# A change to a kernel

A Trainium2 kernel in raw Bass. Each change is traced through the code before it is run; then its result is given, and at the end why.

## The inputs

From the reference program:

~~~python
D_MODEL = 1024
BATCH = 1
SEQ = 512
DEPTH = 2
HEAD_DIM = 64
Q_BLOCK = 128
EPS = 1e-6
NEG_INF = -1e30
A_HEADS = 8
A_PATTERNS = ((128, 1), (512, 4), (2048, 16))
B_HEADS = 4
B_DK = 64
B_DV = 128
B_GATE_RANK = 16
B_GATE_TAU = 16.0
B_CHUNK = 64
C_HEADS = 8
C_KV_HEADS = 2
C_WINDOW = 128
D_HEADS = 8
D_Q_RANK = 384
D_KV_RANK = 256
D_NOPE = 64
D_ROPE = 32
D_V = 64
ROPE_BASE = 10000.0
D_FF = -(-8 * D_MODEL // (3 * 256)) * 256
L0_IN_SIZES = (A_HEADS * HEAD_DIM, A_HEADS * HEAD_DIM, A_HEADS * HEAD_DIM,
               B_HEADS * B_DK, B_HEADS * B_DK, B_HEADS * B_DV, B_HEADS * B_DV, B_GATE_RANK)
L0_IN = sum(L0_IN_SIZES)
L0_MIX = A_HEADS * HEAD_DIM + B_HEADS * B_DV
L1_IN_SIZES = (C_HEADS * HEAD_DIM, C_KV_HEADS * HEAD_DIM, C_KV_HEADS * HEAD_DIM,
               D_Q_RANK, D_KV_RANK, D_ROPE)
L1_IN = sum(L1_IN_SIZES)
L1_MIX = C_HEADS * HEAD_DIM + D_HEADS * D_V
N_EVEN = (DEPTH + 1) // 2
N_ODD = DEPTH // 2
GRID_W = 64
CTX_LEN = 256
N_MIXERS = 2
def setup_inputs(seed=0):
    out = dict(first_inputs(seed))
    for name, value in second_inputs(seed + 1).items():
        if name != "x":
            out[name + "_2"] = value
    return out
def setup_inputs(seed=0):
    import zlib
    import numpy as np
    out = dict(_drawn_inputs(seed))
    spreads = {}
    factors = {'norm_ffn_post': 3.097,
     'gla_norm': 3.304,
     'mla_q_norm': 8.0,
     'mla_kv_norm': 7.469,
     'ctx_2': 2.899,
     'c_ctx_2': 3.631,
     'norm1_g_2': 2.757,
     'norm2_g_2': 3.103,
     'ga_b_in_2': 8.0,
     'ga_ln_g_2': 8.0,
     'ga_ln_b_2': 8.0,
     'ga_b_s_2': 5.233,
     'ga_b_out_2': 8.0,
     'rw_w1_2': 8.0,
     'rw_w2_2': 8.0,
     'rw_a0_2': 3.274,
     'rw_a1_2': 6.447,
     'rw_a2_2': 6.36,
     'rw_k_k_2': 172.128,
     'rw_k_a_2': 2.945,
     'rw_ln_g_2': 6.78,
     'rw_ln_b_2': 62.059,
     'moe_b_grp_2': 8.0,
     'moe_b_exp_2': 8.0,
     'swa_sinks': 24.155}
    for name, (base, spread) in spreads.items():
        noise = np.random.default_rng([zlib.crc32(name.encode()), seed]).standard_normal(out[name].shape)
        drawn = base * np.exp(spread * noise) if base else spread * noise
        out[name] = jnp.asarray(drawn.astype(out[name].dtype))
    for name, factor in factors.items():
        out[name] = (out[name] * factor).astype(out[name].dtype)
    return out
~~~

## The kernel

This version passes the check below. Parts that the changes do not touch are left out, as marked.

~~~python
import math
from contextlib import ExitStack
import numpy as np
import concourse.bass as bass
from concourse import mybir
F32 = mybir.dt.float32
F32R = mybir.dt.float32r
I32 = mybir.dt.int32
ACT = mybir.ActivationFunctionType
ALU = mybir.AluOpType
AX = mybir.AxisListType
P = 128
D = 1024
SEQ = 512
CTX = 256
ALL = SEQ + CTX
KD = D // P
NT = SEQ // P
NA = ALL // P
BANK = 512
EPS = 1e-6
class Stage:
# ... lines 23 to 29 left out
    def sb(self, name, shape, dt=F32):
        return self.stack.enter_context(self.nc.sbuf_tensor(f"{self.name}_{name}", shape, dt))
    def ps(self, name, shape, dt=F32):
        return self.stack.enter_context(self.nc.psum_tensor(f"{self.name}_{name}", shape, dt))
# ... lines 34 to 65 left out
def project(nc, name, hT, n_tok, jobs, const=None, parts=None, mix=None):
# ... lines 67 to 187 left out
        self.tiles = [mem.enter_context(nc.sbuf_tensor(f"{name}_w{b}", [P, width], F32, **sides)) for b in range(ring)]
# ... lines 189 to 192 left out
def project_split(nc, name, S, idle, hT, n_tok, jobs, parts=None, aside=None, fetch=None, shift=None, ring=4, ahead=None, stored=None):
    RAW = len(ahead.tiles) if ahead else ring
    with Stage(nc, name) as st:
        KT = jobs[0]["w"].shape[0] // P
        w = ahead.tiles if ahead else [st.sb(f"w{b}", [P, BANK]) for b in range(RAW)]
        w_hi, w_lo = ([st.sb(f"w_{n}{u}", [P, BANK], F32R) for u in range(2)] for n in ("hi", "lo"))
        x_hi, x_lo = ([st.sb(f"x_{n}{u}", [P, hT.shape[2]], F32R) for u in range(2)] for n in ("hi", "lo"))
# ... lines 200 to 356 left out
        ps = ps[:, 0:columns or ps.shape[1]]
# ... lines 358 to 361 left out
def norm_transpose(nc, name, S, tiles, hT, cols=None, rows=None, h_dram=None, scaled=True, lo=None):
    T = len(tiles)
# ... lines 364 to 515 left out
def even_mixer(nc, name, S, qka, qkb, vrt, gT, bias, wg, brow, tri, normt, hT, following):
# ... lines 517 to 523 left out
    with Stage(nc, name) as st:
# ... lines 525 to 530 left out
        cum, mid, last = st.sb("cum", [P, SEQ]), st.sb("mid", [P, SEQ]), st.sb("last", [P, SEQ])
# ... lines 532 to 559 left out
        with st.block() as block:
# ... lines 561 to 715 left out
            def _(dve):
# ... lines 717 to 724 left out
                def invert(n):
                    dve.wait_ge(exp_ready, 2 * n + 2)
                    nc.vector.reciprocal(rden[:, n, :], den[:, n, :]).then_inc(den_turned, 1)
# ... lines 728 to 736 left out
                invert(0)
                dve.wait_ge(z_biased, 2)
                nc.vector.tensor_scalar(low[:], z[:], 0.0, 1.0 / 16, ALU.min, ALU.mult).then_inc(low_made, 1)
                for m in range(SLOTS):
# ... lines 741 to 746 left out
                    if u == 0 and x + 1 < UNITS:
                        invert(x + 1)
# ... lines 749 to 817 left out
class FirstUnit:
    def __init__(self, nc, name, mem, w_gate_up):
        self.nc, self.source = nc, w_gate_up[0:1].rearrange("a p g k f -> (a p) g k f")
        self.w = mem.enter_context(nc.sbuf_tensor(name + "_w", [P, 2, KD, P], F32, side="right"))
        self.hi, self.lo = (mem.enter_context(nc.sbuf_tensor(f"{name}_w_{n}0", [P, 2, KD, P], F32R, side="right")) for n in ("hi", "lo"))
# ... lines 823 to 825 left out
    def split_high(self, act):
        act.wait_ge(self.loaded, 16)
        for g in range(2):
            self.nc.scalar.activation(self.hi[:, g], self.w[:, g], ACT.Copy).then_inc(self.hi_made, 1)
    def split_low(self, pool):
        for g in range(2):
            pool.wait_ge(self.hi_made, g + 1)
            self.nc.gpsimd.tensor_tensor(self.lo[:, g], self.w[:, g], self.hi[:, g], ALU.subtract)
def swiglu_up(nc, name, S, first, h_hi, h_lo, w_gate_up, guT, ada_w, ada_b, gcol, cols, mods, rows, rows_stored, spare, following):
# ... lines 835 to 842 left out
    with Stage(nc, name) as st:
        w = first.w
        w_hi, w_lo = [first.hi, st.sb("w_hi1", [P, 2, KD, P], F32R)], [first.lo, st.sb("w_lo1", [P, 2, KD, P], F32R)]
        sg = [st.sb(f"gate{u}", [P, SEQ]) for u in range(2)]
        acc = st.sb("ada", [P, 2, AC])
        acc_hi, acc_lo = (st.sb(f"ada_{n}", [P, 2, AC], F32R) for n in ("hi", "lo"))
# ... lines 849 to 862 left out
        AHEAD = 2
        with st.block() as block:
# ... lines 865 to 908 left out
            def _(pe):
                pe.sem_inc(up_ready, AHEAD)
                def unit(s, u):
                    pe.wait_ge(multiplied, s - 1 + AHEAD)
# ... lines 913 to 952 left out
            def _(act):
                act.sem_inc(hi_made, 2)
                def split(s, u):
                    act.wait_ge(loaded, 16 * s + 16)
                    act.wait_ge(up_ready, s - 1 + AHEAD)
                    for g in range(2):
                        nc.scalar.activation(w_hi[u][:, g], w[:, g], ACT.Copy).then_inc(hi_made, 1)
                def gate(s, u):
                    act.wait_ge(gate_ready, s + 1)
                    act.wait_ge(multiplied, s - 1 + AHEAD)
# ... lines 963 to 986 left out
            def _(dve):
                dve.sem_inc(multiplied, AHEAD)
# ... lines 989 to 1012 left out
                def multiply(s, u):
                    dve.wait_ge(gated, s + 1)
                    dve.wait_ge(up_ready, s + 1 + AHEAD)
# ... lines 1016 to 1053 left out
def odd_mixer(nc, name, S, qkc, vq, kvr, w_uq, w_ukv, bias, sink_rows, causal, ropeF, ropeT, q_gain, kv_gain, hT, following):
# ... lines 1055 to 1059 left out
    TURN, KPE, QN, KN, X0, X1, V = range(7)
# ... lines 1061 to 1064 left out
    with Stage(nc, name) as st:
# ... lines 1066 to 1101 left out
        with st.block() as block:
# ... lines 1103 to 1238 left out
            def _(dve):
# ... lines 1240 to 1251 left out
                def invert(n):
                    dve.wait_ge(exp_ready, 2 * n + 2)
                    nc.vector.reciprocal(rden[:, n, :], den[:, n, :]).then_inc(den_turned, 1)
# ... lines 1255 to 1261 left out
                invert(0)
                for m in range(SLOTS):
# ... lines 1264 to 1270 left out
                    if u == 0 and x + 1 < UNITS:
                        invert(x + 1)
# ... lines 1273 to 1331 left out
def project_bridge(nc, name, S, hT, w, post_row, x_tiles, dest=None, gain_row=None, lo=None, first=None, late=None, cols=None, ctx=(), ctx_rows=None, ahead=None, following=None):
# ... lines 1333 to 1335 left out
    T = len(x_tiles)
    with Stage(nc, name) as st:
        raw = ahead.tiles if ahead else [st.sb(f"w{b}", [P, D]) for b in range(RAW)]
        w_hi, w_lo = ([st.sb(f"w_{n}{u}", [P, D], F32R) for u in range(RING)] for n in ("hi", "lo"))
        x_hi, x_lo = ([st.sb(f"x_{n}{u}", [P, SEQ], F32R) for u in range(RING)] for n in ("hi", "lo"))
# ... lines 1341 to 1361 left out
        def place(x, t, h):
            return x[:, 4 * h:4 * h + 4, t * P:(t + 1) * P]
        with st.block() as block:
# ... lines 1365 to 1442 left out
            def _(act):
                squares, rsteps, squares2, rsteps2 = Chain(act, squared), Chain(act, rstd_step), Chain(act, squared2), Chain(act, rstd2_step)
                def move(t):
                    for h in range(2) if lo is not None else (0,):
                        act.wait_ge(turned, 2 * t + h + 1)
                        if cols is None:
                            nc.scalar.activation(place(dest, t, h), turned_bank(t, h), ACT.Copy).then_inc(act_moved, 1)
                        else:
                            move_columns(t, cols, t * P).then_inc(act_moved, 1)
# ... lines 1452 to 1476 left out
                for t in range(T):
# ... lines 1478 to 1486 left out
                    if t:
                        move(t - 1)
# ... lines 1489 to 1496 left out
                if dest is not None:
                    move(T - 1)
            @block.vector
            def _(dve):
                gains = Chain(dve, gained)
                def move(t):
                    for h in range(2) if lo is not None else (1,):
                        if lo is not None:
                            dve.wait_ge(act_moved, 2 * t + h + 1)
                            nc.vector.tensor_tensor(place(lo, t, h), turned_bank(t, h), place(dest, t, h), ALU.subtract).then_inc(dve_moved, 1)
                        else:
                            dve.wait_ge(turned, 2 * t + h + 1)
                            if cols is None:
                                nc.vector.tensor_copy(place(dest, t, h), turned_bank(t, h)).then_inc(dve_moved, 1)
                            else:
                                move_columns(t, cols, t * P).then_inc(dve_moved, 1)
# ... lines 1513 to 1529 left out
                for t in range(T):
# ... lines 1531 to 1538 left out
                    if t:
                        move(t - 1)
# ... lines 1541 to 1549 left out
                if dest is not None:
                    move(T - 1)
# ... lines 1552 to 1554 left out
def start(nc, name, S, early, later, cond, x_tiles, x_rows, hT, gain, following):
    T = len(x_tiles)
    with Stage(nc, name) as st:
# ... lines 1558 to 1563 left out
        with st.block() as block:
# ... lines 1565 to 1573 left out
            def _(act):
# ... lines 1575 to 1582 left out
                def invert(t):
                    act.wait_ge(x_loaded[t], 16)
                    steps.step(nc.scalar.activation(junk[:], x_tiles[t], ACT.Square, accum_out=ss[:, t:t + 1]))
                    steps.step(nc.scalar.activation(ln_ms[:, t:t + 1], ss[:, t:t + 1], ACT.Ln, scale=1.0 / D, bias=S.eps6[:, 0:1]))
                    nc.scalar.activation(rstd[:, t:t + 1], ln_ms[:, t:t + 1], ACT.Exp, scale=-0.5).then_inc(rstd_made, 1)
                def move(t):
                    act.wait_ge(turned, 2 * t + 1)
                    for d in range(4):
                        nc.scalar.activation(hT[:, d, t * P:(t + 1) * P], banks[2 * t][:, d, :], ACT.Identity, scale=gain[:, d:d + 1])
                invert(0)
                for t in range(T):
                    if t + 1 < T:
                        invert(t + 1)
                    move(t)
            @block.vector
            def _(dve):
# ... lines 1599 to 1601 left out
                def move(t):
                    dve.wait_ge(turned, 2 * t + 2)
                    for d in range(4):
                        nc.vector.tensor_scalar(hT[:, 4 + d, t * P:(t + 1) * P], banks[2 * t + 1][:, d, :], gain[:, 4 + d:5 + d], None, ALU.mult)
                normal(0)
                for t in range(T):
                    if t + 1 < T:
                        normal(t + 1)
                    move(t)
# ... lines 1611 to 1620 left out
def first_block(nc, S, a, x_tiles, c_tiles, hT_all, mods, first_rows, after):
    hT = hT_all[:, :, 0:SEQ]
    c = {}
    at = 0
# ... lines 1625 to 1628 left out
    with ExitStack() as mem:
        def sb(n, shape):
            return mem.enter_context(nc.sbuf_tensor(n, shape, F32))
# ... lines 1632 to 1649 left out
    with ExitStack() as mem:
        with mo_memory, ExitStack() as pair:
            hi, lo = (pair.enter_context(nc.sbuf_tensor(f"f0_h_{n}", [P, KD, SEQ], F32R, side="right")) for n in ("hi", "lo"))
            first = FirstUnit(nc, "f0u", pair, a["ffn_w_gate_up"][0])
            project_bridge(nc, "mo0", S, hT, a["ab_w_out"], a["norm_mix_post"][0], x_tiles, hi, a["norm_ffn_pre"][0], lo, first=first, ahead=mo_rows)
# ... lines 1655 to 1657 left out
            swiglu_up(nc, "f0u", S, first, hi, lo, a["ffn_w_gate_up"][0], guT, a["ada_w_2"][0], a["ada_b_2"][0],
# ... lines 1659 to 1663 left out
    with ExitStack() as mem:
        def sb(n, shape):
            return mem.enter_context(nc.sbuf_tensor(n, shape, F32))
# ... lines 1667 to 1684 left out
    with ExitStack() as mem:
        with mo_memory, ExitStack() as pair:
            hi, lo = (pair.enter_context(nc.sbuf_tensor(f"f1_h_{n}", [P, KD, SEQ], F32R, side="right")) for n in ("hi", "lo"))
            first = FirstUnit(nc, "f1u", pair, a["ffn_w_gate_up"][1])
            project_bridge(nc, "mo1", S, hT, a["cd_w_out"], a["norm_mix_post"][1], x_tiles, hi, a["norm_ffn_pre"][1], lo, first=first, ahead=mo_rows)
# ... lines 1690 to 1692 left out
            swiglu_up(nc, "f1u", S, first, hi, lo, a["ffn_w_gate_up"][1], guT, a["ada_w_2"][1], a["ada_b_2"][1],
                      S.rw_norm1, S.mod_cols[1], mods[1], rows, rows_stored, hT, down_rows)
        S.gmi_memory, S.gmi_rows = after, RowsAhead(nc, "gmi_rows", after, a["ga_w_in_2"][:, 0:BANK], 3, "right")
# ... lines 1696 to 1723 left out
E_GROUPS, E_PER, N_EXP, HID = 4, 8, 32, 512
# ... lines 1725 to 1729 left out
def gate_project(nc, name, S, uT, v, stats, ln_cols, ws, offset, ws_loaded, w_out, tiles, streams, gate_rows, R, H):
    gain, shift = ln_cols
    T, G = len(tiles), 3
# ... lines 1733 to 1738 left out
    with Stage(nc, name) as st:
        raw = [st.sb(f"w{b}", [P, BANK]) for b in range(RAW)]
        w_hi, w_lo = ([st.sb(f"w_{n}{u}", [P, D], F32R) for u in range(RING)] for n in ("hi", "lo"))
        x_hi, x_lo = ([st.sb(f"x_{n}{u}", [P, W], F32R) for u in range(RING)] for n in ("hi", "lo"))
# ... lines 1743 to 1775 left out
        with st.block() as block:
# ... lines 1777 to 1901 left out
            def _(act):
# ... lines 1903 to 1907 left out
                def invert(t):
                    act.wait_ge(residual_made, t + 1)
                    squares.step(nc.scalar.activation(xn[t], tiles[t], ACT.Square, accum_out=ss[:, t:t + 1]))
                    squares.step(nc.scalar.activation(ln_ms[:, t:t + 1], ss[:, t:t + 1], ACT.Ln, scale=1.0 / D, bias=S.eps6[:, 0:1]))
                    nc.scalar.activation(rstd[:, t:t + 1], ln_ms[:, t:t + 1], ACT.Exp, scale=-0.5).then_inc(rstd_made, 1)
                def move(t, h, bank):
                    act.wait_ge(turned, 2 * t + h + 1)
                    if h == 0 and 0 < t < G:
                        act.wait_ge(logit_done, t)
                    nc.scalar.activation(xT_of(t)[:, 4 * h:4 * h + 4, :], bank[:].rearrange("p (d n) -> p d n", d=4), ACT.Copy).then_inc(copied, 1)
# ... lines 1918 to 1925 left out
                for s in range(N):
# ... lines 1927 to 1935 left out
                    for t in range(G):
                        if s == KT + 2 + 4 * t:
                            invert(t)
                        if s == KT + 5 + 4 * t:
                            move(t, 0, banks[TURN])
                        if s == KT + 6 + 4 * t:
                            move(t, 1, banks[TURN])
                invert(G)
                for t in range(G, T):
                    if t + 1 < T:
                        invert(t + 1)
                    for h in range(2):
                        move(t, h, banks[2 * (t - G) + h])
# ... lines 1949 to 2036 left out
def route(nc, name, S, H, T, spill_pairs, prefill):
# ... lines 2038 to 2040 left out
    with Stage(nc, name) as st:
# ... lines 2042 to 2045 left out
        rank4, rank8, before, tokens, evens, steps_of, base, spill = (H.consts[n] for n in ("rank4", "rank8", "before", "tokens", "evens", "steps", "base", "spill"))
# ... lines 2047 to 2053 left out
        diff, ediff, den, share = sb("diff", [P, T]), sb("ediff", [P, T]), sb("den", [P, T]), sb("share", [P, T])
        E = [sb(f"E{n}", [P, T, 4, 8]) for n in range(2)]
        both, ahead = sb("both", [P, T, N_EXP]), sb("ahead", [P, T + 1, N_EXP])
        over = sb("over", [P, N_EXP, M])
        counts, blocks, ends, starts = sb("counts", [P, N_EXP]), sb("blocks", [P, N_EXP]), sb("ends", [P, N_EXP]), sb("starts", [P, N_EXP])
        place, late, picked = sb("place", [P, T, N_EXP]), sb("late", [P, T, N_EXP]), sb("picked", [P, T, N_EXP])
# ... lines 2060 to 2076 left out
        with st.block() as block:
# ... lines 2078 to 2083 left out
            def _(pool):
# ... lines 2085 to 2087 left out
                for n in range(2):
                    for w in range(H.streams):
                        of = slice(0, min(NT, T)) if w == 0 else slice(NT, T)
                        width = of.stop - of.start
                        share = weight[:, n, of].rearrange("p (t o) -> p t o", o=1).broadcast_to([P, width, n_pairs])
                        nc.gpsimd.tensor_tensor(in_slot[:, n, of, 1 + w], in_pair[:, n, of], share, ALU.mult).then_inc(shares_made, 1)
# ... lines 2094 to 2113 left out
            def _(dve):
# ... lines 2115 to 2164 left out
                c.mark(V.tensor_tensor(place[:], p_pos[:], table_row(base[:], N_EXP), ALU.add))
                c.step(V.scalar_tensor_tensor(out=late[:], in0=p_pos[:], scalar=float(UNIT), in1=table_row(starts[:], N_EXP), op0=ALU.is_ge, op1=ALU.mult))
                c.step(V.tensor_tensor(place[:], place[:], late[:], ALU.add))
                for n in range(2):
                    c.step(V.tensor_tensor(picked[:], place[:], E[n][:].rearrange("p t g e -> p t (g e)"), ALU.mult))
# ... lines 2170 to 2206 left out
        at = 0
# ... lines 2208 to 2245 left out
    T = len(tiles)
# ... lines 2247 to 2318 left out
class LastShares:
    def __init__(self, nc, name, mem, T):
        def sb(n, shape, dt):
            return mem.enter_context(nc.sbuf_tensor(f"{name}_{n}", shape, dt))
        self.place = sb("place", [P, T * P], F32R)
        self.hi, self.lo = sb("y_hi", [P, D], F32R), sb("y_lo", [P, D], F32R)
SHARES = {4: (0, 2, 2, 1, 2, 1), 6: (1, 3, 3, 2, 2, 1)}
def experts_run(nc, name, S, spill_pairs, H, w_gu, w_d, tiles, gate_rows, token_row, spare, last, ring, slot_loaded, late, last_row, ahead):
    KH = HID // P
    GU = KD // 2
    T, G = len(tiles), len(gate_rows)
# ... lines 2330 to 2337 left out
    with Stage(nc, name) as st:
# ... lines 2339 to 2357 left out
        y_scaled, y_hi_made, y_lo_made, scattered, shares_added = (st.sem(n) for n in ("y_scaled", "y_hi_made", "y_lo_made", "scattered", "shares_added"))
# ... lines 2359 to 2365 left out
        def share_of(k):
            return k % T, cols[k // T], k // T
        with st.block() as block:
# ... lines 2369 to 2422 left out
            def _(pe):
# ... lines 2424 to 2430 left out
                def scatter(i, point):
                    for k in range(first_share[point], first_share[point + 1]):
                        t, c, h = share_of(k)
                        if k == 0:
                            pe.wait_ge(place_made, i + 1)
                            pe.wait_ge(y_scaled, 2 * i + 2)
                        if t == 0:
                            pe.wait_ge(y_lo_made, 2 * i + h + 1)
                        if 3 <= k < ASIDE:
                            pe.wait_ge(shares_added, B * i + B + k - 2)
                        at = slice(t * P, (t + 1) * P)
                        nc.tensor.matmul(share_bank(k)[:], last.place[:, at], last.hi[:, c], start=True, stop=False)
                        nc.tensor.matmul(share_bank(k)[:], last.place[:, at], last.lo[:, c], start=False, stop=True).then_inc(scattered, 1)
                def weights(s, half, second):
                    place = ahead.of(s, half) if second else None
                    return ring[:, s, half] if place is None else place[0]
# ... lines 2447 to 2455 left out
                def pair(i, first=False, second=False):
# ... lines 2457 to 2459 left out
                    if not first:
                        pe.wait_ge(shares_added, B * i + B)
                    for s in range(GU):
# ... lines 2463 to 2470 left out
                        if s < GU - 1 and not first:
                            scatter(i, s)
                    pe.wait_ge(gathered, 16 * i + 32)
                    turn_x()
                    if not first:
                        scatter(i, GU - 1)
                        scatter(i, GU)
# ... lines 2478 to 2481 left out
                    if not first:
                        scatter(i, GU + 1)
                    pe.wait_ge(a_copied, i + 1)
                    if not first:
                        pe.wait_ge(shares_added, B * i + B + ASIDE)
# ... lines 2487 to 2495 left out
                pe.sem_inc(scattered, B)
# ... lines 2497 to 2506 left out
            def _(act):
                spilled = spilled_pairs(act)
                def copy_x():
                    nc.scalar.activation(xT[:, 0:4, :], p_x[0][:], ACT.Copy).then_inc(x_copied[0], 1)
                def pair(i):
                    act.wait_ge(slot_used, RING * i + GU)
                    act.wait_ge(gated, i + 1)
                    nc.scalar.activation(sg[:], p_g[:], ACT.Silu).then_inc(silu_ready, 1)
                    act.wait_ge(a_turned, i + 1)
                    nc.scalar.activation(aT[:], p_a[:], ACT.Copy).then_inc(a_copied, 1)
                    act.wait_ge(x_turned, 2 * i + 3)
                    copy_x()
                    for h, c in enumerate(cols):
                        act.wait_ge(y_scaled, 2 * i + h + 3)
                        nc.scalar.activation(last.hi[:, c], yg[:, c], ACT.Copy).then_inc(y_hi_made, 1)
                act.wait_ge(x_turned, 1)
                copy_x()
                with act.Fori(0, BASE_PAIRS) as i:
                    pair(i)
                with act.Fori(0, spill_pairs) as j:
                    with act.If(j < spilled):
                        pair(j + BASE_PAIRS)
            @block.vector
            def _(dve):
                V = nc.vector
                spilled = spilled_pairs(dve)
                def copy_x():
                    V.tensor_copy(xT[:, 4:8, :], p_x[1][:]).then_inc(x_copied[1], 1)
                def add_shares(i, point):
                    for k in range(first_share[point], first_share[point + 1]):
                        t, c, _ = share_of(k)
                        dve.wait_ge(scattered, B * i + k + 1)
                        V.tensor_tensor(tiles[t][:, c], tiles[t][:, c], share_bank(k)[:], ALU.add).then_inc(shares_added, 1)
                def next_rows(i):
                    V.tensor_copy(rows[:], H.table[:, bass.ds(i + 1, 1)]).then_inc(rows_ready, 1)
                def pair(i, first=False):
                    next_rows(i)
                    if not first:
                        dve.wait_ge(shares_added, B * i + B)
                        for s in range(GU - 1):
                            add_shares(i, s)
                    dve.wait_ge(silu_ready, i + 1)
                    dve.wait_ge(slot_used, RING * i + GU)
                    V.tensor_tensor(act_in[:], sg[:], p_u[:], ALU.mult).then_inc(gated, 1)
                    if not first:
                        add_shares(i, GU - 1)
                        add_shares(i, GU)
                        add_shares(i, GU + 1)
                    dve.wait_ge(x_turned, 2 * i + 4)
                    copy_x()
                    if first:
                        dve.wait_ge(rows_loaded, 16 * n_rows)
                    V.tensor_copy(here[:], H.slots[:, :, bass.ds(i, 1)]).then_inc(here_read, 1)
                    dve.wait_ge(here_read, i + 1)
                    V.tensor_scalar(last.place[:], iota, here[:, 0, :], None, ALU.is_equal).then_inc(place_made, 1)
                    ins = V.tensor_scalar(grow, gates[0], here[:, 1, :], None, ALU.mult)
                    if G > 1:
                        ins.then_inc(grow_step, 1)
                        dve.wait_ge(grow_step, i + 1)
                        ins = V.scalar_tensor_tensor(out=grow, in0=gates[1], scalar=here[:, 2, :], in1=grow, op0=ALU.mult, op1=ALU.add)
                    ins.then_inc(grow_made, 1)
                    dve.wait_ge(grow_made, i + 1)
                    dve.wait_ge(slot_used, RING * i + RING)
                    for h, c in enumerate(cols):
                        V.tensor_tensor(yg[:, c], p_y[h][:], grow[:, c], ALU.mult).then_inc(y_scaled, 1)
                    for h, c in enumerate(cols):
                        dve.wait_ge(y_scaled, 2 * i + h + 3)
                        dve.wait_ge(y_hi_made, 2 * i + h + 1)
                        V.tensor_tensor(last.lo[:, c], yg[:, c], last.hi[:, c], ALU.subtract).then_inc(y_lo_made, 1)
                dve.sem_inc(gated, 1)
                dve.sem_inc(shares_added, 2 * B)
                dve.sem_inc(place_made, 1)
                dve.sem_inc(y_lo_made, 2)
                dve.sem_inc(y_scaled, 2)
                dve.wait_ge(x_turned, 2)
                copy_x()
                pair(0, first=True)
                with dve.Fori(1, BASE_PAIRS) as i:
                    pair(i)
                with dve.Fori(0, spill_pairs) as j:
                    with dve.If(j < spilled):
# ... lines 2588 to 2604 stand in the diff
            @block.sync
            def _(sp):
                if following:
                    following.load(sp)
                if hT is None:
                    for t in range(T):
                        sp.wait_ge(scaled, t + 1)
                        sp.dma_start(out[t * P:(t + 1) * P, :], tiles[t][0]).then_inc(stored, 16)
                    sp.wait_ge(stored, 16 * T)
            @block.scalar
            def _(act):
                steps = Chain(act, act_step)
                def invert(t):
                    act.wait_ge(shares_added, 2 * t + 2)
                    steps.step(nc.scalar.activation(junk[:], tiles[t][0], ACT.Square, accum_out=ss[:, t:t + 1]))
                    steps.step(nc.scalar.activation(ln_ms[:, t:t + 1], ss[:, t:t + 1], ACT.Ln, scale=1.0 / D, bias=S.eps6[:, 0:1]))
                    nc.scalar.activation(rstd[:, t:t + 1], ln_ms[:, t:t + 1], ACT.Exp, scale=-0.5).then_inc(rstd_made, 1)
# ... lines 2622 to 2644 stand in the diff
                    if hT is None:
                        V.scalar_tensor_tensor(out=tiles[t][0], in0=tiles[t][0], scalar=rstd[:, t:t + 1], in1=gain, op0=ALU.mult, op1=ALU.mult).then_inc(scaled, 1)
                    else:
                        if t >= 2:
                            dve.wait_ge(turned, t - 1)
                        V.tensor_scalar(diag[t % 2][:], S.ident[:], rstd[:, t:t + 1], None, ALU.mult).then_inc(diagonal_made, 1)
# ... lines 2651 to 2677 stand in the diff
                        pe.wait_ge(act_moved, t - TURNS + 1)
                        pe.wait_ge(dve_moved, t - TURNS + 1)
                    for d in range(KD):
# ... lines 2681 to 2691 stand in the diff
            "before": (i[:, None] < i[None, :]).astype(np.float32),
            "evens": np.tile(np.arange(0, 2 * max(SPILL_PAIRS), 2, dtype=np.float32), (P, 1)),
            "unit_steps": np.tile(np.arange(UNIT, 2 * NA * UNIT, UNIT, dtype=np.float32), (P, 1)),
            "unit_base": np.tile(np.arange(0, N_EXP * UNIT, UNIT, dtype=np.float32), (P, 1)),
            "unit_spill": np.tile(UNIT * (N_EXP - 1 - np.arange(N_EXP, dtype=np.float32)), (P, 1)),
            "token_row": np.arange(NA * P, dtype=np.float32),
            "token_ids": (np.arange(NA)[None, :] * P + i[:, None]).astype(np.float32)}
SECOND_COLS = (("norm1_g_2", 2 * KD), ("ga_b_in_2_u", W_GMLP // P), ("ga_ln_g_2", GROUPS), ("ga_ln_b_2", GROUPS))
class Routing:
    def __init__(self, nc, name, mem, a, T, streams, spill_pairs):
        def sb(n, shape, dt=F32):
            return mem.enter_context(nc.sbuf_tensor(f"{name}_{n}", shape, dt))
        n_pairs = BASE_PAIRS + spill_pairs
        self.h = dram(nc, name + "_h", [T * P, D])
        self.h_stored = nc.alloc_semaphore(name + "_h_stored")
        self.weight = sb("weight", [P, 2, T])
        self.streams = streams
        self.slots = sb("slots", [P, 1 + streams, n_pairs])
        self.consts, self.loads = {}, []
        for n, (w, src, dt) in route_consts(a, T, spill_pairs).items():
            self.consts[n] = sb(n, [P, w], dt)
            self.loads.append((self.consts[n][:], src))
        self.table, self.rows, self.spilled = sb("table", [P, n_pairs + 1], I32), sb("first_rows", [P, 1], I32), sb("spilled", [1, 2 * spill_pairs + 1], I32)
        self.logits = sb("logits", [P, T, 36])
EARLY_SLOTS = (5, 4)
class ExtraSlots:
    def __init__(self, places, loaded):
        self.places, self.loaded = places, loaded
    def of(self, s, half):
        for n, (slot, side, tile) in enumerate(self.places):
            if (slot, side) == (s, half):
                return tile, self.loaded[n]
        return None
def moe(nc, name, S, a, layer, streams, R, H, sum_sq, gate_rows, spare, finish, last_row=None):
    tiles = [(t, w) for ts, w in streams for t in ts]
    T = len(tiles)
    spill_pairs = SPILL_PAIRS[layer]
    assert 2 * spill_pairs >= 2 * T * P // UNIT - 1
    w_gu, w_d = a["moe_w_gu_2"][layer], a["moe_w_down_2"][layer]
    slot_loaded = S.ring_sems[layer]
    GU = KD // 2
    with ExitStack() as shares:
        last = LastShares(nc, name + "_last", shares, T)
        with nc.sbuf_tensor(f"{name}_ring", [P, RING, 2, 2, D], F32) as ring, nc.sbuf_tensor(f"{name}_extra", [P, 2, 2, D], F32) as extra:
            first = [(ring[:, s, half], slot_source(s, half, w_gu, w_d), slot_loaded[s]) for s in range(RING) for half in range(2)]
            ahead = ExtraSlots([(0, 0, extra[:, 0]), (0, 1, extra[:, 1]), (1, 0, spare[-1].rearrange("p (k f) -> p k f", k=2))], [nc.alloc_semaphore(f"{name}_extra_loaded{n}") for n in range(3)])
            second = [(dst, slot_source(s, 2 + half, w_gu, w_d), done) for (s, half, dst), done in zip(ahead.places, ahead.loaded)]
            early, late = first[0:2 * EARLY_SLOTS[layer]], first[2 * EARLY_SLOTS[layer]:] + second
            with ExitStack() as mem:
                if sum_sq is not None:
                    xn = [mem.enter_context(nc.sbuf_tensor(f"{name}_xn{t}", [P, D], F32)) for t in range(T)]
                    moe_front(nc, name + "f", S, [t for t, _ in tiles], [w for _, w in tiles], R, sum_sq, xn, H.h, H.h_stored, H.logits, H.loads, early)
                    early = []
                route(nc, name + "r", S, H, T, spill_pairs, early)
            S.gathered = S.pool_sems[layer][0]
            experts_run(nc, name + "e", S, spill_pairs, H, w_gu, w_d, [t for t, _ in tiles], gate_rows, a["token_row"][0:T * P], spare, last, ring, slot_loaded, late, last_row, ahead)
        finish(last)
class MixerTables:
    def __init__(self, tables, late, late_loaded, step, added):
        self.tables, self.late, self.late_loaded, self.step, self.added = tables, late, late_loaded, step, added
    def load(self, sp, t):
        self.tables.load(sp, t)
        if t == self.step:
            sp.wait_ge(self.added, NA)
            sp.dma_start(*self.late).then_inc(self.late_loaded, 16)
    def loaded(self, sp):
        self.tables.loaded(sp)
        sp.wait_ge(self.late_loaded, 16)
def gmlp(nc, S, a, x_tiles, c_tiles, hT, mods, R, H):
    tiles = x_tiles + c_tiles
    with ExitStack() as mem:
        def sb(n, shape):
            return mem.enter_context(nc.sbuf_tensor("gm_" + n, shape, F32))
        uT, v = sb("uT", [P, GROUPS, ALL]), sb("v", [P, NA, W_GMLP])
        stats = sb("stats", [P, NA, W_GMLP // BANK, 6])
        gate_rows = [mods[w, 2 * D:3 * D].partition_broadcast(P) for w in range(2)]
        ws, offset = sb("w_s", [P, GROUPS, P]), sb("offset", [P, GROUPS, P])
        bias_u = S.second_cols[:, 2 * KD:2 * KD + W_GMLP // P]
        with ExitStack() as mem2:
            brow = mem2.enter_context(nc.sbuf_tensor("gm_brow", [P, W_GMLP], F32))
# ... lines 2772 to 2818 left out
    S.rp_memory = ExitStack()
    S.rp_rows = RowsAhead(nc, "rp2_rows", S.rp_memory, a["rw_wk_2"][:, 0:BANK], 4, "right")
# ... lines 2821 to 2850 left out
HEADS, HK = 16, 64
# ... lines 2852 to 2859 left out
        self.nc, self.hT, self.xx = nc, hT, xx
    def shift(self, steps, k):
        hT, xx, C, V = self.hT, self.xx, CTX, self.nc.vector
# ... lines 2863 to 2891 left out
class FirstHead:
    def __init__(self, nc, name, mem, a, kF, rF, sgF, aF):
        def sb(n, shape):
            return mem.enter_context(nc.sbuf_tensor(f"{name}_{n}", shape, F32, side="right"))
# ... lines 2896 to 2910 left out
def rwkv_scan(nc, name, S, a, kF, rF, sgF, aF, vS, y, bonus_rows, wo, last, ahead_of):
# ... lines 2912 to 2924 left out
    with Stage(nc, name) as st:
# ... lines 2926 to 2944 left out
        T = sb("T", [P, STEPS, CH])
# ... lines 2946 to 2953 left out
        bank = [st.ps(f"bank{n}", [P, BANK]) for n in range(8)]
# ... lines 2955 to 2969 left out
        lo, hi = slice(0, HK), slice(HK, P)
# ... lines 2971 to 2988 left out
        with st.block() as block:
            @block.sync
            def _(sp):
# ... lines 2992 to 2994 left out
                def load_v(h):
                    for z, rows in ((0, lo), (1, hi)):
# ... lines 2997 to 3148 left out
            def _(dve):
# ... lines 3150 to 3217 left out
                def body(h, walk, ahead):
# ... lines 3219 to 3254 left out
                    def add_bonus():
                        dve.wait_ge(v_loaded[u], (h // 2) * 32 + 32)
                        dve.wait_ge(s["bon_read"], h + 1)
                        for rows, v in ((lo, vs[u][lo, CSTEPS::2, :]), (hi, vs[u][hi, CSTEPS:, :][:, ::-1, :][:, 1::2, :])):
# ... lines 3259 to 3291 left out
            def _(pe):
                def mmul(out, lhsT, rhs, start=True, stop=True):
                    for r in (lo, hi):
                        mm = nc.tensor.matmul(out[r], lhsT[r], rhs[r], start=start, stop=stop, skip_group_check=True)
                    return mm
                def side(n):
                    return (lo, hi)[n % 2]
                def to_rows(i, lhsT, rhs, start=False, stop=False):
                    for r, n in ((lo, i), (hi, lat - 1 - i)):
                        mm = nc.tensor.matmul(y_psum[side(n), n // 2 * HK:n // 2 * HK + HK], lhsT[r], rhs[r], start=start, stop=stop, skip_group_check=True)
                    return mm
                def turned(out, src, diagonal):
                    for r in (lo, hi):
# ... lines 3305 to 3349 left out
                def body(h, walk, ahead):
# ... lines 3351 to 3359 left out
                    def bonus(crossed):
# ... lines 3361 to 3368 left out
                        for m in range(NT):
                            for r, n in ((lo, 2 * m + crossed), (hi, 2 * m + 1 - crossed)):
# ... lines 3371 to 3471 left out
        at = 0
# ... lines 3473 to 3486 left out
def walk_finish(nc, name, S, a, walk, y, bonus, gate, wo, x_tiles, mods, R, H):
    halves = [slice(0, BANK), slice(BANK, D)]
    lat = SEQ // CH
    lo, hi = slice(0, HK), slice(HK, P)
    EARLY = D - P
    early, last = slice(0, EARLY), slice(EARLY, D)
    NE, LAST = EARLY // HK, HEADS - 1
    K7 = NT
    TURNS = [(0, 0), (0, 1), (1, 0), (1, 1), (2, 0), (2, 1), (K7, 0), (3, 0), (3, 1)]
    with Stage(nc, name) as st:
        gain, row = st.sb("gain", [P, D]), st.sb("row", [P, D])
        g = [st.sb(f"gate{u}", [P, EARLY]) for u in range(2)]
        w_hi, w_lo = ([st.sb(f"w_{n}{k}", [P, D], F32R) for k in range(KD)] for n in ("hi", "lo"))
# ... lines 3500 to 3505 left out
        x_hi, x_lo = ([st.sb(f"x_{n}{u}", [P, KD - 1, P], F32R) for u in range(2)] for n in ("hi", "lo"))
        x7_hi, x7_lo = (st.sb(f"x7_{n}", [P, NT, P], F32R) for n in ("hi", "lo"))
        sq_last = squares_of[0][:, 0:NT * P].rearrange("p (t c) -> p t c", c=P)
        g_last = x7_hi[:].bitcast(F32)
        bank = [st.ps(f"bank{n}", [P, BANK]) for n in range(8)]
# ... lines 3511 to 3536 left out
        def order(t, h):
            return TURNS.index((t, h)) + 1
        with st.block() as block:
# ... lines 3540 to 3566 left out
            def _(pe):
                def mmul(out, lhsT, rhs, start=True, stop=True):
                    for r in (lo, hi):
                        mm = nc.tensor.matmul(out[r], lhsT[r], rhs[r], start=start, stop=stop, skip_group_check=True)
                    return mm
                def to_rows(i, lhsT, rhs, start=False, stop=False):
                    for r, n in ((lo, i), (hi, lat - 1 - i)):
                        mm = nc.tensor.matmul(y_psum[(lo, hi)[n % 2], n // 2 * HK:n // 2 * HK + HK], lhsT[r], rhs[r], start=start, stop=stop, skip_group_check=True)
# ... lines 3575 to 3685 left out
            def _(act):
# ... lines 3687 to 3702 left out
                def invert(t):
                    u = t % 2
                    act.wait_ge(var_made, t + 1)
                    A(ln_var[u][:], var[u][:], ACT.Ln, scale=1.0 / HK, bias=S.eps[:, 2:3]).then_inc(ln_made, 1)
                    act.wait_ge(ln_made, t + 1)
                    A(rstd[u][:], ln_var[u][:], ACT.Exp, scale=-0.5).then_inc(rstd_made, 1)
# ... lines 3709 to 3735 left out
                ASIDE = {1: (square, 0), 2: (square, 1), 3: (invert, 0), 8: (square, 2), 9: (invert, 1)}
# ... lines 3737 to 3754 left out
                invert(2)
# ... lines 3756 to 3759 left out
                invert(3)
# ... lines 3761 to 3869 left out
        self.tiles = {n: memory.enter_context(nc.sbuf_tensor(f"rg_first_{n}", [P, KD, w], F32)) for n, w in (("w", P), ("a", P), ("g", self.RANK))}
        self.tiles_loaded = nc.alloc_semaphore("rg_first_loaded")
        self.sources = {"w": a["rw_w1_2"], "a": a["rw_a1_2"], "g": a["rw_g1_2"]}
        self.at = at
# ... lines 3874 to 3879 left out
def rwkv_gates(nc, name, S, a, hT, xx, c, sgF, aF, gate, ahead, pending, first_head, keys_stored, lent):
# ... lines 3881 to 3885 left out
    with Stage(nc, name) as st:
# ... lines 3887 to 3901 left out
        lo, hi = slice(0, HK), slice(HK, P)
# ... lines 3903 to 3909 left out
        with st.block() as block:
# ... lines 3911 to 3984 left out
            def _(pe):
# ... lines 3986 to 4004 left out
                for s, (kind, d, z) in enumerate(slots):
# ... lines 4006 to 4018 left out
                    elif z == 0:
                        free(s)
                        free(s + 1)
                        for o in (slice(0, CTX), slice(CTX, ALL)):
                            for u, r in enumerate((lo, hi)):
# ... lines 4024 to 4028 left out
def rwkv(nc, S, a, x_tiles, c_tiles, hT, mods, mem, take_rows):
    c = {}
    at = 0
# ... lines 4032 to 4037 left out
    wo = [dram(nc, f"rw_wo_{n}", [D, D]) for n in ("hi", "lo")]
# ... lines 4039 to 4123 left out
def network(nc, a, out):
    Stage.zeroed = []
    S = Shared()
    with ExitStack() as mem:
        def sb(n, shape):
            return mem.enter_context(nc.sbuf_tensor(n, shape, F32))
        S.ring_sems = [[nc.alloc_semaphore(f"slot_loaded{l}{n}") for n in range(RING)] for l in range(2)]
        S.pool_sems = [[nc.alloc_semaphore(f"pool_dma{l}{n}") for n in range(1)] for l in range(2)]
        S.ident, S.ones, S.eps = sb("identity", [P, P]), sb("ones", [P, P]), sb("epsilons", [P, 4])
        S.eps6 = S.eps[:, 0:1]
        S.first_cols, S.second_cols, S.rw_cols = sb("first_columns", [P, 37]), sb("second_columns", [P, 64]), sb("rwkv_columns", [P, 88])
        mod_cols = sb("mod_columns", [P, 2, 4, KD])
        S.mod_cols = [[(mod_cols[:, l, 0], mod_cols[:, l, 1]), (mod_cols[:, l, 2], mod_cols[:, l, 3])] for l in range(2)]
        S.cond = sb("condition", [P, KD, 2])
        S.rw_norm1 = S.rw_cols[:, 10 * KD:11 * KD]
# ... lines 4139 to 4143 left out
        def take_hT():
            taken.append(1)
            return hT_mem.enter_context(nc.sbuf_tensor(f"hT{len(taken)}", [P, KD, ALL], F32))
        def take(n, shape):
            return hT_mem.enter_context(nc.sbuf_tensor(n, shape, F32))
        hT = take_hT()
        S.take, S.take_hT, S.free_hT = take, take_hT, hT_mem.close
# ... lines 4151 to 4159 left out
        S.xc = xc
# ... lines 4161 to 4179 left out
~~~

## The check

Each version is built for the chip and then run in the instruction-level simulator with its race detector on. The run must end, and the outputs must be finite and agree with the reference within bounds. A version can fail by a data race, a semaphore race, a deadlock, NaN or inf, wrong values, a read of memory that it has not written, or a refusal by the build. The simulator fills memory that was never written with NaN and refuses most reads of bytes that still belong to an earlier tile. The race detector takes semaphore waits and drains, with what follows from them, as order. Queue order serves between TensorE's matmuls and transposes, except in the row-tile case below; on another engine it does not order a compute instruction's write after an earlier compute instruction's read, whatever the distance. It also counts as data races, when nothing orders them, two engines on one PSUM bank and 32-partition quadrant, reads included; two matmuls from different row tiles of one tiling mode into one bank and quadrant; and two Pool instructions in which different Q7 cores both read or both write the same 16 partitions, the cores being counted from each operand's start partition. A wait on an engine's compute instruction covers its earlier compute instructions. Most reads of SBUF or PSUM bytes last written under another tensor's name are refused, padding included.

## Change 1, to the kernel above

~~~diff
--- before.py
+++ after.py
@@ -2588,17 +2588,20 @@
                         pair(j + BASE_PAIRS)
 def finish_norm(nc, name, S, tiles, last, hT=None, gain=None, out=None, following=None):
     T = len(tiles)
-    TURNS = 3
+    TURNS, AHEAD = 2, 2
+    BY_ACT = 3
     cols = (slice(0, BANK), slice(BANK, D))
     with Stage(nc, name) as st:
         junk = st.sb("squares", [P, D])
         diag = [st.sb(f"rstd_diagonal{u}", [P, P]) for u in range(2)]
         ss, ln_ms, rstd = st.sb("sum_sq", [P, T]), st.sb("ln_ms", [P, T]), st.sb("rstd", [P, T])
-        share = [st.ps(f"share{u}", [P, BANK]) for u in range(2)]
+        share = [st.ps(f"share{u}", [P, BANK]) for u in range(2 * AHEAD)]
         banks = [st.ps(f"bank{b}", [P, 4, P]) for b in range(2 * TURNS)]
         scattered, shares_added = st.sem("scattered"), st.sem("shares_added")
         act_step, rstd_made, diagonal_made, turned, act_moved, dve_moved = (st.sem(n) for n in ("act_step", "rstd_made", "diagonal_made", "turned", "act_moved", "dve_moved"))
         scaled, stored = st.sem("scaled"), st.sem("stored")
+        def share_of(t, h):
+            return share[2 * (t % AHEAD) + h]
         def bank(t, d):
             return banks[2 * (t % TURNS) + d // 4][:, d % 4, :]
         with st.block() as block:
@@ -2622,23 +2625,23 @@
                 def move(t):
                     _, (gain_col, shift_col), at = tiles[t]
                     act.wait_ge(turned, t + 1)
-                    for d in range(4):
+                    for d in range(BY_ACT):
                         ins = nc.scalar.activation(hT[:, d, at:at + P], bank(t, d), ACT.Identity, scale=gain_col[:, d:d + 1], bias=shift_col[:, d:d + 1])
                     ins.then_inc(act_moved, 1)
                 nc.scalar.preload_act_table_set("natural_log_exp_and_others")
+                invert(0)
                 for t in range(T):
-                    invert(t)
-                    if hT is not None and t:
-                        move(t - 1)
-                if hT is not None:
-                    move(T - 1)
+                    if t + 1 < T:
+                        invert(t + 1)
+                    if hT is not None:
+                        move(t)
             @block.vector
             def _(dve):
                 V = nc.vector
                 def add(t):
                     for h, c in enumerate(cols):
                         dve.wait_ge(scattered, 2 * t + h + 1)
-                        V.tensor_tensor(tiles[t][0][:, c], tiles[t][0][:, c], share[h][:], ALU.add).then_inc(shares_added, 1)
+                        V.tensor_tensor(tiles[t][0][:, c], tiles[t][0][:, c], share_of(t, h)[:], ALU.add).then_inc(shares_added, 1)
                 def finish(t):
                     dve.wait_ge(rstd_made, t + 1)
                     dve.wait_ge(shares_added, 2 * t + 2)
@@ -2651,27 +2654,26 @@
                 def move(t):
                     _, (gain_col, shift_col), at = tiles[t]
                     dve.wait_ge(turned, t + 1)
-                    for d in range(4, 8):
+                    for d in range(BY_ACT, KD):
                         ins = V.tensor_scalar(hT[:, d, at:at + P], bank(t, d), gain_col[:, d:d + 1], shift_col[:, d:d + 1], ALU.mult, ALU.add)
                     ins.then_inc(dve_moved, 1)
                 add(0)
+                add(1)
                 for t in range(T):
-                    if t + 1 < T:
-                        add(t + 1)
                     finish(t)
-                    if hT is not None and t:
-                        move(t - 1)
-                if hT is not None:
-                    move(T - 1)
+                    if t + AHEAD < T:
+                        add(t + AHEAD)
+                    if hT is not None:
+                        move(t)
             @block.tensor
             def _(pe):
                 def scatter(t):
                     for h, c in enumerate(cols):
-                        if t:
-                            pe.wait_ge(shares_added, 2 * t + h - 1)
+                        if t >= AHEAD:
+                            pe.wait_ge(shares_added, 2 * (t - AHEAD) + h + 1)
                         at = slice(t * P, (t + 1) * P)
-                        nc.tensor.matmul(share[h][:], last.place[:, at], last.hi[:, c], start=True, stop=False)
-                        nc.tensor.matmul(share[h][:], last.place[:, at], last.lo[:, c], start=False, stop=True).then_inc(scattered, 1)
+                        nc.tensor.matmul(share_of(t, h)[:], last.place[:, at], last.hi[:, c], start=True, stop=False)
+                        nc.tensor.matmul(share_of(t, h)[:], last.place[:, at], last.lo[:, c], start=False, stop=True).then_inc(scattered, 1)
                 def turn(t):
                     pe.wait_ge(diagonal_made, t + 1)
                     if t >= TURNS:
@@ -2681,11 +2683,12 @@
                         mm = nc.tensor.matmul(bank(t, d), tiles[t][0][:, d * P:(d + 1) * P], diag[t % 2][:], start=True, stop=True)
                     mm.then_inc(turned, 1)
                 scatter(0)
+                scatter(1)
                 for t in range(T):
-                    if t + 1 < T:
-                        scatter(t + 1)
                     if hT is not None:
                         turn(t)
+                    if t + AHEAD < T:
+                        scatter(t + AHEAD)
 def route_tables():
     i = np.arange(P)
     return {"rank8": np.tile(np.arange(8, 0, -1, dtype=np.float32), (P, 1)),
~~~

### Trace

1. Hunks in order.
   - `TURNS` goes from 3 to 2, and `AHEAD = 2` and `BY_ACT = 3` are new.
   - `share` grows from 2 to 4 PSUM tiles, `banks` shrinks from 6 to 4, and `share_of(t, h)` is new.
   - The ScalarE `move` covers `range(BY_ACT)`, that is d = 0, 1, 2. Its loop now runs `invert(0)`, then `invert(t + 1)` and `move(t)`.
   - VectorE `add` reads `share_of(t, h)`, and its `move` covers d = 3 to 7. Its loop becomes `add(0)`, `add(1)`, then `finish(t)`, `add(t + 2)`, `move(t)`.
   - TensorE `scatter` waits with a lag of `AHEAD`. Its order is `scatter(0)`, `scatter(1)`, then `turn(t)`, `scatter(t + 2)`.

2. Space. Each share tile is [P, 512] in fp32, 2 KiB, one bank. Each of `banks` is [P, 4, P] in fp32, also 2 KiB. The count is 4 + 4 = 8 banks against 6 + 2 = 8 before. No SBUF tile changes, so this fits.

3. Share slots. For t = 0 the slots are `share[0]` and `share[1]`, for t = 1 they are `share[2]` and `share[3]`, and for t = 2 they are 0 and 1 again. Is slot 0 overwritten by `scatter(2)` before VectorE has read it? TensorE waits `shares_added >= 2 * 0 + 0 + 1 = 1`, which add(0), h = 0 posts on completion. For h = 1 it waits for 2. For t = 5 and h = 1 it waits for 2 * 3 + 2 = 8, which add(3) posts as its second. The adds run in order, so each wait names the right reader. On the other side, `dve.wait_ge(scattered, 2 * t + h + 1)` puts the read after the closing matmul of its pair. The share banks are ordered.

4. Could the new order deadlock? Take T = 6 with `hT` given.
   - TensorE runs scatter(0) and scatter(1) without a wait, so `scattered` reaches 4.
   - VectorE runs add(0) and add(1), so `shares_added` reaches 4, and finish(0) waits `rstd_made >= 1`.
   - ScalarE invert(0) needs `shares_added >= 2`, which is met. The diagonal follows, then turn(0) raises `turned` to 1.
   - TensorE scatter(2) needs 1 and 2, both present. VectorE add(2) needs `scattered` at 5 and 6, which scatter(2) gives.
   - ScalarE invert(1) needs 4, and move(0) needs `turned >= 1`.
   - VectorE move(0) needs `turned >= 1`, and finish(1) needs `rstd_made >= 2`, from invert(1).
   - turn(2) needs `act_moved >= 1` and `dve_moved >= 1`. Neither move(0) depends on turn(2).
   - At the end invert(5) needs 12, given by add(5) after scatter(5), which TensorE issues after turn(3). turn(3) needs diagonal 4 and moves of t = 1, all earlier.
   No cycle appears.

5. The case `hT is None`, with T = 4, has no turn. TensorE scatter(2) and scatter(3) wait only for adds 0 and 1. VectorE finish(t) scales `tiles[t][0]` in place after `rstd_made >= t + 1`, so after ScalarE has squared that tile. This closes, and the store waits on `scaled`.

6. Diagonals. finish(2) rewrites `diag[0]` after `dve.wait_ge(turned, t - 1)`, that is `turned >= 1`, posted by the last matmul of turn(0). finish(5) waits `turned >= 4`, after turn(3), the last reader of `diag[1]`. The same pairing holds at each t.

7. Turned banks between TensorE and its readers. `bank(t, d)` is `banks[2 * (t % TURNS) + d // 4][:, d % 4, :]`. turn(2) rewrites `banks[0]` and `banks[1]`, and its waits are `t - TURNS + 1 = 1` on both `act_moved` and `dve_moved`. Each `ins.then_inc` sits on the last instruction of its move, and a wait on it covers the earlier ones. TensorE against both readers is ordered.

8. Do the two readers stay in separate banks under `BY_ACT = 3`? At t = 0 ScalarE reads d = 0, 1, 2, all with d // 4 = 0, so `banks[0]`. VectorE starts at d = 3, where 3 // 4 = 0 and 3 % 4 = 3, so it reads `banks[0][:, 3, :]`. Then d = 4 to 7 lie in `banks[1]`. Before the change the split at 4 fell on the bank boundary. Now both engines read `banks[0]` over all 128 partitions, so all four quadrants coincide. The bytes are disjoint, yet the Trainium skill's PSUM page states that ScalarE and VectorE reads of one bank and quadrant collide even at disjoint columns, giving `PSUM_COLLISION` and wrong read data.

9. Is there an order between these two reads? ScalarE move(0) begins after `act.wait_ge(turned, t + 1)` = 1, and VectorE move(0) after `dve.wait_ge(turned, t + 1)` = 1, the same event.
   - For VectorE after ScalarE, VectorE would have to wait, directly or through another engine, on `act_moved` or something posted later by ScalarE. Before move(0) it has waited `rstd_made >= 1` and `scattered >= 6`. `rstd_made` 1 precedes ScalarE move(0), and scatter(2) waits for no move.
   - For ScalarE after VectorE move(0), ScalarE would have to wait, directly or through another engine, on `dve_moved` or a later VectorE post. invert(1) waits `shares_added >= 4`, posted by add(1), before VectorE move(0).
   - The only waits on `act_moved` and `dve_moved` shown are those of turn(t), for t >= 2, which come afterwards.
   So the pair is unordered.

10. A middle trip, t = 3. Both read `banks[2]`: ScalarE d = 0 to 2, VectorE d = 3. ScalarE has waited `shares_added >= 10` for invert(4), posted by add(4). VectorE runs add(4) inside iteration 2, before its move(3). VectorE has waited `rstd_made >= 4` and `scattered >= 12`, neither after ScalarE move(3). At t = 5 both wait only `turned >= 6` for the move, with `banks[2]` shared again. Every trip has the same gap.

11. Remaining places. Destination slices `hT[:, d, at:at + P]` are disjoint, with d = 0 to 2 on one engine and 3 to 7 on the other, and together cover all eight. The fp32 operands of both moves are legal for PSUM reads. The call lines of `finish_norm` are left out, but the `hT` branches exist for the layer whose output feeds the next stage.

12. Weighing. Slots, waits and bank count close, and no deadlock shows. The split at d = 3 puts ScalarE and VectorE on one bank and quadrant with no ordering wait, in every trip with `hT`. The forecast is that the race detector reports a PSUM bank conflict, first at t = 0 in `banks[0]`.

Verdict before the run: it fails with a data race (chance of passing: 3 in 100).

### Result

The version failed with a data race.

~~~text
PsumBankConflict: PSUM bank conflict (core 0): DVE READ(moe0c_bank0) and the earlier Activation READ(moe0c_bank0) both use PSUM bank 4, partitions 0-31, and nothing orders them: the earlier instruction is Activation instruction #1174 and engine DVE is only synchronized with Activation instructions through #1168.
Prior Instruction I-16101 : ACT Activation out=[dt.float32@hT1_set+1792:[[6144, 128], [1, 128]]] in=[dt.float32@moe0c_bank0_set+256:[[512, 128], [1, 128]], dt.float32@mod_columns_set+42:[[64, 128], [1, 1]], dt.float32@mod_columns_set+34:[[64, 128], [1, 1]], 0] func=ActivationFunctionType.Identity  update:S[moe0c_act_moved]++1
Current Instruction I-16164 : DVE TensorScalarPtr wait:S[moe0c_turned]>=1 out=[dt.float32@hT1_set+2560:[[6144, 128], [1, 128]]] in=[dt.float32@moe0c_bank0_set+384:[[512, 128], [1, 128]], dt.float32@mod_columns_set+35:[[64, 128], [1, 1]], dt.float32@mod_columns_set+43:[[64, 128], [1, 1]]] op0=AluOpType.mult reverse0=False op1=AluOpType.add reverse1=False apply_transpose=False is_tensor_scalar_addr=False is_scalar_tensor_tensor=False is_tensor_tensor_scan=False negate_second_output=False 
~~~

## Trying a fix

Step 8 found this fault. The earlier Activation read at `moe0c_bank0_set+256` is d = 2; the DVE read at `+384` is d = 3, both in PSUM bank 4. `BY_ACT = 3` sets it off; a split at 4 gives each reader its own bank without another wait.

~~~diff
--- before.py
+++ after.py
@@ -2590,5 +2590,5 @@
     T = len(tiles)
     TURNS, AHEAD = 2, 2
-    BY_ACT = 3
+    BY_ACT = 4
     cols = (slice(0, BANK), slice(BANK, D))
     with Stage(nc, name) as st:
~~~

With `BY_ACT = 4`, ScalarE reads only `banks[2 * (t % TURNS)]` and VectorE only the next one, on every trip. All eight values of d stay covered, and each `then_inc` still sits on the last instruction of its move. The total stays at eight banks. The remaining risk is a second fault in the two-deep share slots or the new loop order, which the first report could have hidden; their printed waits close, so a pass is likely. Chance of passing: 94 in 100.

The patched version passed the check.

The run confirms that the split at 4 cures the fault: each engine has its own bank of a pair, with no wait added, and the share slots and loop order printed here pass with it. The patched version was not run on a chip. It gives up the three-and-five split of the moves and keeps the rest of the change.

## Why change 1 failed

The rule that decides the case is that two engines may not use one PSUM bank and quadrant unordered, reads included. It comes from the check and from the Trainium skill's PSUM page. Before the change, `range(4)` and `range(4, 8)` put the split on the bank boundary, so the shared wait on `turned` was enough.

A chip would be harmed if the reads overlapped. That page measured ScalarE-read with VectorE-read raising `PSUM_COLLISION` and mostly returning wrong data, disjoint columns included. This kernel on a chip: not run.

The trace in hindsight. The forecast was right, and by the true cause. Steps 8 and 9 decided it: one found the shared bank, the other the missing order.

The recounts hold: eight banks before and after, `shares_added` 8 for `scatter(5)` at h = 1, 10 for `invert(4)`, and `turned` 4 for `finish(5)`.

T = 6 and T = 4 were assumed, since the call lines are left out. The message shows `hT1` being written, so the `hT` branch of step 11 does run. The pass of the patched version supports the share slots, waits and loop order of steps 3 to 7, which the patch leaves as the change made them.

To carry over. When a change moves the split of PSUM reads between ScalarE and VectorE, compute the bank of each index on both sides of the new boundary. Accesses by two engines to one bank and quadrant, reads or writes, need an order between them, through a semaphore wait, a drain or what follows from these, even at disjoint columns.
